# A change to a kernel

A Trainium2 kernel in raw Bass. Each change is traced through the code before it is run; then its result is given, and at the end why.

## The inputs

From the reference program:

~~~python
D_MODEL = 2048
BATCH = 1
SEQ = 256
DEPTH = 1
N_META = 16
BLOCK_Q = 128
D_MIX = D_MODEL
D_ATTN = D_MIX // 2
D_CONV = D_MIX - D_ATTN
ATTN_HEAD_DIM = 128
N_ATTN_HEADS = D_ATTN // ATTN_HEAD_DIM
CONV_GROUP_DIM = 128
N_CONV_GROUPS = D_CONV // CONV_GROUP_DIM
GROUP_DIM = 128
N_GROUPS = D_MIX // GROUP_DIM
CONV_WIDTH = 3
D_FF = -(-8 * D_MODEL // (3 * 256)) * 256
D_IN = 3 * D_ATTN + 3 * D_CONV + N_ATTN_HEADS
EPS = 1e-6
NEG = -1e30
HEAD_DIM = 128
ATTN_WIDTH = D_MODEL // 2
ATTN_HEADS = ATTN_WIDTH // HEAD_DIM
POOL_WIDTH = D_MODEL // 2
POOL_WINDOWS = (2, 4, 8, 16)
POOL_GROUPS = len(POOL_WINDOWS)
POOL_GROUP_WIDTH = POOL_WIDTH // POOL_GROUPS
DILATED_PATTERNS = ((128, 1), (512, 4), (2048, 16))
SUB_BLOCK = 128
D_FF_2 = 4 * D_MODEL
ROPE_THETA = 10000.0
LN_EPS = 1e-5
DEEPNORM_ALPHA = (2.0 * DEPTH) ** 0.25
DEEPNORM_BETA = (8.0 * DEPTH) ** -0.25
IN_WIDTH = 3 * ATTN_WIDTH + POOL_WIDTH + 2 * D_MODEL
_drawn_inputs = setup_inputs
def setup_inputs(seed=0):
    out = dict(first_inputs(seed))
    for name, value in second_inputs(seed + 1).items():
        if name != "x":
            out[name + "_2"] = value
    return out
def setup_inputs(seed=0):
    import zlib
    import numpy as np
    out = dict(_drawn_inputs(seed))
    spreads = {}
    factors = {'out_gain': 3.715,
     'norm_ffn': 5.068,
     'final_norm': 2.877,
     'pool_scale_2': 4.137,
     'ln_mix_b_2': 2.691,
     'ln_ff_b_2': 2.769}
    for name, (base, spread) in spreads.items():
        noise = np.random.default_rng([zlib.crc32(name.encode()), seed]).standard_normal(out[name].shape)
        drawn = base * np.exp(spread * noise) if base else spread * noise
        out[name] = __import__('jax').numpy.asarray(drawn.astype(out[name].dtype))
    for name, factor in factors.items():
        out[name] = (out[name] * factor).astype(out[name].dtype)
    return out
~~~

## The kernel

This version passes the check below. Parts that the changes do not touch are left out, as marked.

~~~python
from contextlib import ExitStack
import numpy as np
import concourse.bass as bass
from concourse import mybir
F32 = mybir.dt.float32
F32R = mybir.dt.float32r
I32 = mybir.dt.int32
ALU = mybir.AluOpType
ACT = mybir.ActivationFunctionType
AX_X = mybir.AxisListType.X
P = 128
D = 2048
KT = D // P
SEQ = 256
META = 16
TOK = META + SEQ
HEADS = 8
D_FF1 = 5632
D_FF2 = 8192
NEG = -1e30
RMS_EPS = 1e-6
LN_EPS = 1e-5
ALPHA = 2.0 ** 0.25
SCALE = float(P) ** -0.5
UNIT_K = 2
BLOCK = 4
UNIT = UNIT_K * BLOCK * P
RAW = 5
SPLIT = 4
OUT_BANKS = 6
HEAD_STEPS = 16
CONV_TOK = SEQ + 2
POOL_WINDOWS = (2, 4, 8, 16)
# ... lines 34 to 38 left out
REAL = slice(META, TOK)
PARAMS = {}
# ... lines 41 to 46 left out
N_PARAMS = _at
C_IDENT, C_FREQ, C_SIGN, C_RAMP = 0, P, P + 1, P + 2
C_TAIL = C_RAMP + 4 * 16
N_CONST = C_TAIL + 1
class Tile:
    def __init__(self, n, stage, j, block):
        self.n, self.stage, self.j, self.block, self.tau = n, stage, j, block, None
class Block:
    def __init__(self, stage, weight, keys, units, operand, cols, kts, tail, group):
        self.stage, self.weight, self.units, self.operand, self.cols = stage, weight, units, operand, cols
        self.kts, self.tail, self.group, self.tiles = kts, tail, group, [Tile(None, stage, j, self) for j in keys]
class Plan:
    def __init__(self):
        self.blocks, self.stream, self.steps, self.first_step = [], [], [], {}
        self.tiles, self.finish, self.first_tile, self.last_tile = [], {}, {}, {}
    def block(self, stage, weight, b, keys, n_units, operand, cols, tail=0, kt0=0, per_unit=UNIT_K, u0=0, group=0):
        units = list(range(len(self.stream), len(self.stream) + n_units))
        self.stream.extend((weight, b, u0 + u) for u in range(n_units))
        kts = [[kt0 + per_unit * u + i for i in range(per_unit)] for u in range(n_units)]
        blk = Block(stage, weight, keys, units, operand, cols, kts, tail, group)
        self.blocks.append(blk)
        for t in blk.tiles:
# ... lines 69 to 87 left out
def make_plan():
# ... lines 89 to 134 left out
    for gi, n in enumerate(GROUPS2):
# ... lines 136 to 138 left out
        for b in range(4):
            last = gi == len(GROUPS2) - 1 and b == 3
            plan.block("ff2", "w_ff2", b, range(4 * b, 4 * b + 4), n // UNIT_K, "a", "pair", tail=3 * last,
                       u0=base // UNIT_K, group=gi)
# ... lines 143 to 145 left out
    def __init__(self, eng):
        self.e, self.passed = eng, {}
    def wait_ge(self, sem, value):
        if value > self.passed.get(id(sem), 0):
            self.e.wait_ge(sem, value)
            self.passed[id(sem)] = value
def two_blocks(nc, w, tokens, params, consts, mask1, mask2, positions, out):
# ... lines 153 to 156 left out
    with ExitStack() as ctx:
        def sb(name, shape, dt=F32):
            return ctx.enter_context(nc.sbuf_tensor(name, shape, dt))
        def sem(name):
            return ctx.enter_context(nc.semaphore(name))
        ROW, PLACE = SEQ + 2, 48
        TAIL = slice(96, P)
# ... lines 164 to 199 left out
        out_bank = [ctx.enter_context(nc.psum_tensor(f"out_bank{i}", [P, 512], F32)) for i in range(OUT_BANKS)]
        side_bank = [ctx.enter_context(nc.psum_tensor(f"side_bank{i}", [P, 512], F32)) for i in range(2)]
        def part(op, kt, i, n=SEQ):
            at = PLACE + ROW * (2 * (kt % 2) + i)
            return op[:, kt // 2, at:at + n]
        def parts(op, kt, n=SEQ):
            at = PLACE + ROW * 2 * (kt % 2)
            return op[:, kt // 2, at:at + 2 * ROW].rearrange("p (i t) -> p i t", i=2)[:, :, 0:n]
        def affine_column(i, x):
            rows = b_op[:, :, PLACE:PLACE + 4 * ROW].rearrange("p m (o i t) -> p m o i t", o=2, i=2)
            return rows[:, :, :, i, SEQ + x]
        def bank_of(t):
            return out_bank[t.n % OUT_BANKS]
        def freed(t):
            return t.n + 1 - N_KEY_TILES
        def p_col(name, i):
            c = PARAMS[name] + i
            return par[:, c:c + 1]
# ... lines 218 to 281 left out
        def unit_free(u):
            if u in unit_reads:
                return unit_read, unit_reads[u]
            return tile_done, block_of[u].tiles[-1].n + 1
        hi_at, lo_at = {}, {}
        for m in range(SPLIT, len(split_unit)):
            due = last_step[split_unit[m - SPLIT]] + 1
            more = m + 1 == len(split_unit) or last_step[split_unit[m + 1 - SPLIT]] + 1 == due
            hi_at.setdefault(due, []).append(m)
            lo_at.setdefault(due if more else due + 1, []).append(m)
        hi_at.setdefault(0, []).insert(0, SPLIT - 1)
        lo_at.setdefault(1, []).insert(0, SPLIT - 1)
        def stage_tiles(*stages):
            return [t for t in plan.tiles if t.stage in stages]
# ... lines 296 to 299 left out
        N_KEY_TILES = first_tile["q", 0].n
# ... lines 301 to 314 left out
        u_tiles = stage_tiles("u")
        pool_step_of = {u_tiles[4 * (j // 4)].tau + 5 + (11 * sum(window_adds[4 * (j // 4):j + 1])) // 5: j
                        for j in range(8)}
        def head_at(step, first):
            hd, rest = divmod(step - first, HEAD_STEPS)
            return hd if rest == 0 and 0 <= hd < HEADS else None
        def tiles_at(step, part, *stages):
            for t in finish.get(step - max(0, part - 1), ()):
                if t.stage in stages and t.stage != "pool":
                    yield t
        square_step = {hd: CONV0 + 25 + HEAD_STEPS * hd for hd in range(HEADS)}
        square_step |= {HEADS + j: conv_tile["gate_b", j].tau + (7 if j == 7 else 6) for j in range(8)}
        square_order = sorted(square_step, key=lambda g: (square_step[g], g))
        square_no = {g: i for i, g in enumerate(square_order)}
        square_at = {}
        for g in square_order:
            square_at.setdefault(square_step[g], []).append(g)
        group_calls = [(CONV0 + HEAD_STEPS * 4 + 13, (0, 1, 2, 3)),
                       (conv_tile["gate_b", 3].tau + 13, (8, 9, 10, 11)),
                       (CONV0 + HEAD_STEPS * HEADS + 18, (4, 5, 6, 7)),
                       (conv_tile["gate_b", 7].tau + 13, (12, 13, 14, 15))]
        y1_order = [g for _, groups in group_calls for g in groups]
        y1_no = {g: i for i, g in enumerate(y1_order)}
        pair_at = {}
        pair_base = [0, 2, 4, 6]
        for c, (at, groups) in enumerate(group_calls):
            for x in range(0, len(groups), 2):
                pair_at[at + 4 + x * 2] = (c, pair_base[c] + x // 2, x, groups[x:x + 2])
        Q0 = start_of["q", 0]
        HEADS2 = U0 + 19
        FORGET = Q0 + 18
        SQUARE0 = 18
        RMS_AT = [(Q0, 3), (last_tile["out", 0].tau + 11, 3), (last_tile["down", 3].tau + 11, 3)]
        RMS_STARTS = [(0, P, TOK - P), (META, META + P), (META, META + P)]
        RMS_FROM = [0, META, META]
        rms_base = [0, 10, 19]
        LN_TILES = [stage_tiles("out2"), [t for t in stage_tiles("ff2") if t.block.group == 3]]
        LN_MEAN_AT = [tiles[3].tau + 9 for tiles in LN_TILES]
        AFFINE = GU0 + 40
        LN_ROWS_AT = [(LN_TILES[0][15].tau + 13, 3)]
        LAST = LN_TILES[1][15].tau
        PE_FROM, END_BANKS, BY_VECTOR = 6, (10, 11, 12, 13, 14), (3, 7, 11, 14)
        end_banks = [bank_of(LN_TILES[1][j]) for j in END_BANKS]
        def centre_step(l, j):
            if l == 0 and j >= 12:
                return LN_TILES[l][15].tau + (j - 12) + 1
            if l == 0 and j >= 4:
                return LN_TILES[l][j].tau + 4
            return LN_TILES[l][3].tau + 14 + 3 * j if j < 4 else LN_TILES[l][j].tau
        centre_at = [{}, {}]
        for l in range(2):
            for j in range(KT):
                centre_at[l].setdefault(centre_step(l, j), []).append(j)
        NORMED = start_of["ff2", 0]
        END = LAST + 6
        side_of, side_release = {}, []
        def sync_program(eng):
            s = Lane(eng)
            loaded = [0]
            def load_unit():
                m = loaded[0]
                weight, b, u = plan.stream[m]
                if m >= RAW:
                    old = m - RAW
                    if old in split_no:
                        s.wait_ge(lo_split, split_no[old] + 1)
                    else:
                        s.wait_ge(tile_done, block_of[old].tiles[-1].n + 1)
                s.e.dma_start(raw[:, m % RAW, :], w[weight][b, u]).then_inc(raw_landed[m % RAW], 16)
                loaded[0] += 1
            def load_tokens(i):
                s.e.dma_start(h[:, 2 * i:2 * i + 2, :], tokens[:, 2 * i:2 * i + 2, :]).then_inc(tokens_landed[i], 16)
            half = UNIT // 2
            weight, b, u = plan.stream[0]
            s.e.dma_start(raw[:, 0, 0:half], w[weight][b, u, :, 0:half]).then_inc(first_landed, 16)
            s.e.dma_start(raw[:, 0, half:UNIT], w[weight][b, u, :, half:UNIT]).then_inc(raw_landed[0], 16)
            loaded[0] = 1
            load_unit()
            load_tokens(1)
            load_unit()
            load_tokens(2)
            load_unit()
            load_unit()
            for i in range(3, KT // 2):
                load_tokens(i)
            s.e.dma_start(con[:, :], consts).then_inc(consts_landed, 16)
            s.e.dma_start(masks[:, 0:sum(KEYS1)], mask1).then_inc(masks_landed, 16)
            gu_units = [u for blk in plan.blocks if blk.stage == "gu" for u in blk.units]
            k2_units = [u for blk in plan.blocks if blk.stage == "k2" for u in blk.units]
            while loaded[0] < len(plan.stream):
                if loaded[0] == gu_units[14]:
                    s.wait_ge(rms_spread, 2)
                    s.e.dma_start(work[6][:, 0:SEQ].bitcast(I32), positions).then_inc(positions_landed, 16)
                if loaded[0] == k2_units[6]:
                    s.wait_ge(y_attn, HEADS)
                    s.e.dma_start(masks[:, :], mask2).then_inc(masks_landed, 16)
                load_unit()
            for i in range(KT // 2):
                by_vector = sum(j < 2 * i + 2 for j in BY_VECTOR)
                s.wait_ge(out_ready, 2 * i + 2 - by_vector)
                if by_vector:
                    s.wait_ge(out_ready_v, by_vector)
                s.e.dma_start(out[:, 2 * i:2 * i + 2, :], h[:, 2 * i:2 * i + 2, REAL]).then_inc(outputs_stored, 16)
            s.wait_ge(outputs_stored, 16 * (KT // 2))
        def tensor_program(eng):
            t_ = Lane(eng)
            def take_side(kind, key, sem_free, value):
                i = len(side_release)
                if i >= 2:
                    t_.wait_ge(*side_release[i - 2])
                side_release.append((sem_free, value))
                side_of[kind, key] = side_bank[i % 2]
                return side_bank[i % 2]
            def wait_operand(blk, kt):
                stage, g = blk.stage, blk.group
                if stage in ("k", "f", "q", "v", "conv"):
                    t_.wait_ge(in1_split, kt + 1)
                elif stage == "out":
                    t_.wait_ge(y1_split, max(y1_no[x] for x in range(kt + 1)) + 1)
                elif stage == "gu":
                    t_.wait_ge(norm_split, kt + 1)
                elif stage == "down":
                    t_.wait_ge(hidden_split, hidden_base[g] + kt + 1)
                elif stage in ("k2", "q2", "v2", "u", "gate"):
                    t_.wait_ge(norm_split, KT + kt + 1)
                elif stage == "ba":
                    t_.wait_ge(attn2_split, kt + 1)
                elif stage == "bp":
                    t_.wait_ge(bank_free, pool_tile[kt - 8].n + 1)
                elif stage == "out2":
                    t_.wait_ge(merged_split, kt + 1)
                elif stage == "ff1":
                    if g == 0:
                        t_.wait_ge(affine_split, 2)
                        t_.wait_ge(ln_split, kt + 1)
                    else:
                        t_.wait_ge(normed_split, kt + 1)
                elif stage == "ff2":
                    t_.wait_ge(ff_split, ff_base[g] + kt + 1)
            def moving(blk, cols, kt):
                if blk.operand == "a" and blk.stage not in ("k", "f", "q", "v", "conv"):
                    return part(a_late, kt, 0), part(a_late, kt, 1), parts(a_late, kt)
                if blk.operand == "a":
                    lo, hi = {"all": (0, TOK), "pair": (META, TOK), "conv": (META - 2, TOK)}[cols]
                    return a_op[:, kt, 0, lo:hi], a_op[:, kt, 1, lo:hi], a_op[:, kt, :, lo:hi]
                n = ROW if cols == "affine" else SEQ
                return part(b_op, kt, 0, n), part(b_op, kt, 1, n), parts(b_op, kt, n)
            def wait_bank(tile):
                if tile.n >= OUT_BANKS:
                    old = plan.tiles[tile.n - OUT_BANKS]
                    if old.n < N_KEY_TILES:
                        t_.wait_ge(k_copied, old.n + 1)
                    else:
                        t_.wait_ge(bank_free, freed(old))
            def first_unit(blk):
                for kt in range(UNIT_K):
                    if kt == 0:
                        t_.wait_ge(lo_first, 1)
                    else:
                        t_.wait_ge(lo_split, 1)
                    t_.wait_ge(in1_split, kt + 1)
                    a_hi, a_lo = a_op[:, kt, 0, :], a_op[:, kt, 1, :]
                    for x, tile in enumerate(blk.tiles):
                        at = kt * BLOCK * P + x * P
                        to = bank_of(tile)[:, 0:TOK]
                        wh, wl = w_hi[:, 0, at:at + P], w_lo[:, 0, at:at + P]
                        t_.e.matmul(to, wh, a_hi, start=kt == 0, stop=False, skip_group_check=True)
                        t_.e.matmul(to, wh, a_lo, start=False, stop=False, skip_group_check=True)
                        mm = t_.e.matmul(to, wl, a_hi, start=False, stop=False, skip_group_check=True)
                mm.then_inc(unit_read)
            def forget_product(blk):
                tile, slot = blk.tiles[0], split_no[blk.units[0]] % SPLIT
                to = bank_of(tile)[0:32 + HEADS, 0:TOK]
                t_.wait_ge(lo_split, split_no[blk.units[0]] + 1)
                wait_bank(tile)
                for kt in range(KT):
                    both = w_hi[:, slot, 64 * kt:64 * kt + 32 + HEADS]
                    t_.e.matmul(to, both, a_op[:, kt, 0, :], start=kt == 0, stop=False, skip_group_check=True)
                    mm = t_.e.matmul(to, both, a_op[:, kt, 1, :], start=False, stop=kt == KT - 1, skip_group_check=True)
                mm.then_inc(tile_done)
            def product_step(blk, units, x):
                tile = blk.tiles[x]
                bank = bank_of(tile)
                cols = "pair" if blk.stage == "conv" and tile.j[0] == "gate_b" else blk.cols
                width = len(blk.tiles) * P
                final = units[-1] == blk.units[-1]
                for u in units:
                    slot = split_no[u] % SPLIT
                    t_.wait_ge(lo_split, split_no[u] + 1)
                    ku = blk.kts[u - blk.units[0]]
                    for i, kt in enumerate(ku):
                        wait_operand(blk, kt)
                        a_hi, a_lo, a_both = moving(blk, cols, kt)
                        n_col = a_hi.shape[-1]
                        start = u == blk.units[0] and i == 0
                        stop = u == blk.units[-1] and i == len(ku) - 1
                        if start:
                            wait_bank(tile)
                        at = i * width + x * P
                        wh, wl = w_hi[:, slot, at:at + P], w_lo[:, slot, at:at + P]
                        if cols == "pair" and kt % 2 == 0:
                            t_.e.matmul(bank[:, :], wh, a_both, start=start, stop=False, skip_group_check=True)
                            mm = t_.e.matmul(bank[:, 0:SEQ], wl, a_hi, start=False, stop=stop, skip_group_check=True)
                        elif cols == "pair":
                            t_.e.matmul(bank[:, 0:SEQ], wl, a_hi, start=False, stop=False, skip_group_check=True)
                            mm = t_.e.matmul(bank[:, :], wh, a_both, start=False, stop=stop, skip_group_check=True)
                        else:
                            to = bank[:, 0:n_col]
                            t_.e.matmul(to, wh, a_hi, start=start, stop=False, skip_group_check=True)
                            t_.e.matmul(to, wh, a_lo, start=False, stop=False, skip_group_check=True)
                            mm = t_.e.matmul(to, wl, a_hi, start=False, stop=stop, skip_group_check=True)
                        if stop:
                            mm.then_inc(tile_done)
                        elif not final and x == len(blk.tiles) - 1 and i == len(ku) - 1:
                            mm.then_inc(unit_read)
            def pool_step(blk_units):
                for u in blk_units:
                    blk = block_of[u]
                    t_.wait_ge(raw_landed[u % RAW], 16 * (u // RAW + 1))
                    for tile in blk.tiles:
                        bank = bank_of(tile)
                        g, m = tile.j // 2, tile.j % 2
                        wait_bank(tile)
                        for kt in range(2):
                            at = (g % 2) * 512 + kt * 256 + m * P
                            t_.wait_ge(u_pooled, 3 * (2 * g + kt + 1))
                            mm = t_.e.matmul(bank[:, 0:SEQ], raw[:, u % RAW, at:at + P], ytile[:, 8 + 2 * g + kt, :],
                                             start=kt == 0, stop=kt == 1)
                        mm.then_inc(tile_done)
            def rms(step):
                for r, (at, gap) in enumerate(RMS_AT):
                    if step == at:
                        n = len(RMS_STARTS[r])
                        bank = take_side("rms_sums", r, rms_step, rms_base[r] + 1)
                        if r == 0:
                            t_.wait_ge(square1_added, KT - 1)
                            t_.wait_ge(set_up, 1)
                        else:
                            t_.wait_ge(h_summed, (KT - 1) * r)
                        for i, s in enumerate(RMS_STARTS[r]):
                            mm = t_.e.matmul(bank[:, i:i + 1], acc[:, s:s + P], ones[:, 0:1], start=True, stop=True)
                        mm.then_inc(rms_summed)
                    if step == at + 4 * gap + (r == 0):
                        n = len(RMS_STARTS[r])
                        bank = take_side("rms_spread", r, row_ready, r + 1)
                        t_.wait_ge(rms_step, rms_base[r] + 7 + n)
                        for i, s in enumerate(RMS_STARTS[r]):
                            s -= RMS_FROM[r]
                            diag = work[6 + i // 2][:, i % 2 * P:(i % 2 + 1) * P]
                            mm = t_.e.matmul(bank[:, s:s + P], ones[:, :], diag, start=True, stop=True)
                        mm.then_inc(rms_spread)
            def first_mixer(step):
                if step == FORGET + 24:
                    bank = take_side("forget", 0, c_ready, 1)
                    t_.wait_ge(forget_step, 10)
                    t_.wait_ge(consts_landed, 16)
                    for i in range(2):
                        a = META + i * P
                        mm = t_.e.transpose(bank[:, 8 * i:8 * i + 8], csum[:, a:a + P], con[H8, 0:HEADS])
                    mm.then_inc(c_turned)
                for tile in tiles_at(step, 3, "v"):
                    hd = tile.j
                    bank = take_side("v", hd, v_moved, 2 * hd + 2)
                    src = work[hd % 4]
                    t_.wait_ge(bank_free, freed(tile))
                    t_.wait_ge(consts_landed, 16)
                    for n in range(2):
                        t_.e.transpose(bank[:, n * P:(n + 1) * P], src[:, n * P:(n + 1) * P], ident)
                    t_.e.transpose(bank[:, 2 * P:3 * P], src[:, TOK - P:TOK], ident).then_inc(v_turned)
                if (hd := head_at(step, CONV0)) is not None:
                    bank = take_side("scores", hd, masked, 2 * hd + 2)
                    sel = pick[:, hd:hd + 1].to_broadcast([P, P])
                    t_.wait_ge(q_scaled, hd + 1)
                    t_.wait_ge(k_scaled, hd + 1)
                    t_.wait_ge(forget_step, 11)
                    t_.wait_ge(rows_zeroed, 1)
                    t_.wait_ge(pick_ready, 1)
                    for i, (n, o) in enumerate(zip(KEYS1, (0, KEYS1[0]))):
                        t_.e.matmul(bank[:, o:o + n], q[:, hd, i * P:(i + 1) * P], k[:, hd, 0:n], start=True, stop=False)
                        mm = t_.e.matmul(bank[:, o:o + n], sel, cneg[:, 0:n], start=False, stop=True)
                    mm.then_inc(scored)
                if (hd := head_at(step, CONV0 + 14)) is not None:
                    pr = probs[:, hd % 2, :]
                    for kt in range(2):
                        bank = take_side("probs", (hd, kt), p_moved, 3 * hd + 2 + kt)
                        t_.wait_ge(normed_p, 3 * hd + 3)
                        for i in range(2):
                            mm = t_.e.transpose(bank[:, i * P:(i + 1) * P],
                                                pr[:, i * SEQ + kt * P:i * SEQ + (kt + 1) * P], ident)
                        if kt == 0:
                            mm = t_.e.transpose(bank[:, SEQ:SEQ + P], pr[:, 2 * SEQ + META - P:2 * SEQ + META], ident)
                        mm.then_inc(p_turned)
                if (hd := head_at(step, CONV0 + 23)) is not None:
                    bank = take_side("values", hd, y_attn, hd + 1)
                    hs = slice(hd * P, (hd + 1) * P)
                    t_.wait_ge(p_moved, 3 * hd + 3)
                    t_.wait_ge(v_moved, 2 * hd + 2)
                    t_.e.matmul(bank[:, 0:SEQ], v[:, 0, hs], probs_t[:, 0:SEQ], start=True, stop=False,
                                skip_group_check=True)
                    t_.wait_ge(tails_zeroed, 2)
                    t_.e.matmul(bank[:, P:SEQ], v[:, 2, hs], probs_t2[:, :], start=False, stop=False,
                                skip_group_check=True)
                    t_.e.matmul(bank[:, 0:SEQ], v[:, 1, hs], probs_t[:, SEQ:2 * SEQ], start=False, stop=True,
                                skip_group_check=True).then_inc(attended)
                for g in square_at.get(step - 3, ()):
                    i = square_no[g]
                    bank = take_side("square", g, y_mean, i + 1)
                    t_.wait_ge(y_squared, i + 1)
                    for n in range(2):
                        mm = t_.e.matmul(bank[:, n:n + 1], square_buf[i % 2][:, n * P:(n + 1) * P], ones[:, 0:1],
                                         start=True, stop=True)
                    mm.then_inc(y_summed)
                if step - 3 in pair_at:
                    c, pair, x, groups = pair_at[step - 3]
                    bank = take_side("groups", pair, group_normed, 2 * pair + 2)
                    t_.wait_ge(group_diag, 4 * pair + 4)
                    for i in range(4):
                        diag = work[6 + i // 2][:, i % 2 * P:(i % 2 + 1) * P]
                        mm = t_.e.matmul(bank[:, i * P:(i + 1) * P], ones[:, :], diag, start=True, stop=True)
                    mm.then_inc(group_spread)
            def second_mixer(step):
                for tile in tiles_at(step, 7, "v2"):
                    hd = tile.j
                    bank = take_side("v2", hd, v2_moved, hd + 1)
                    t_.wait_ge(v2_scaled, hd + 1)
                    for n in range(2):
                        mm = t_.e.transpose(bank[:, n * P:(n + 1) * P], work[hd % 4][:, n * P:(n + 1) * P], ident)
                    mm.then_inc(v2_turned)
                if (hd := head_at(step, HEADS2)) is not None:
                    bank = take_side("scores2", hd, masked2, hd + 1)
                    t_.wait_ge(roped, HEADS + hd + 1)
                    for i, (n, o) in enumerate(zip(KEYS2, (0, KEYS2[0]))):
                        mm = t_.e.matmul(bank[:, o:o + n], q[:, hd, i * P:(i + 1) * P], k[:, hd, 0:n],
                                         start=True, stop=True)
                    mm.then_inc(scored2)
                if (hd := head_at(step, HEADS2 + 16)) is not None:
                    bank = take_side("probs2", hd, p_moved2, hd + 1)
                    t_.wait_ge(normed_p2, 5 * hd + 5)
                    for a in (0, P, 2 * P):
                        mm = t_.e.transpose(bank[:, a:a + P], probs[:, hd % 2, a:a + P], ident)
                    mm.then_inc(p_turned2)
                if (hd := head_at(step, HEADS2 + 25)) is not None:
                    bank = take_side("values2", hd, attn2_split, hd + 1)
                    hs = slice(hd * P, (hd + 1) * P)
                    t_.wait_ge(p_moved2, hd + 1)
                    t_.wait_ge(v2_moved, hd + 1)
                    t_.e.matmul(bank[:, 0:SEQ], v[:, 0, hs], probs_t[:, 0:SEQ], start=True, stop=False,
                                skip_group_check=True)
                    t_.e.matmul(bank[:, P:SEQ], v[:, 1, hs], probs_t[:, SEQ:3 * P], start=False, stop=True,
                                skip_group_check=True).then_inc(attended2)
            def layer_norm(step):
                for l in range(2):
                    if step == LN_MEAN_AT[l]:
                        bank = take_side("ln_mean", l, ln_shift, l + 1)
                        t_.wait_ge(ln_first, 2 * l + 1)
                        t_.wait_ge(ln_summed, 31 * l + 3)
                        t_.e.matmul(bank[:, 0:SEQ], ones[:, :], acc[:, REAL], start=True, stop=True).then_inc(ln_mean)
                    if l == 1:
                        end_sums(step)
                        continue
                    at, gap = LN_ROWS_AT[l]
                    if step == at:
                        bank = take_side("ln_total", l, ln_step, 14 * l + 1)
                        t_.wait_ge(ln_summed, 31 * l + 31)
                        t_.wait_ge(ln_centred, KT * (l + 1))
                        t_.wait_ge(ln_squared, KT * (l + 1))
                        for i in range(2):
                            s = META + i * P
                            t_.e.matmul(bank[:, i:i + 1], acc[:, s:s + P], ones[:, 0:1], start=True, stop=False)
                            t_.e.matmul(bank[:, i:i + 1], h[:, KT - 1, s:s + P], ones[:, 0:1], start=False, stop=True)
                        last = work[(KT - 1) % 3]
                        for i in range(2):
                            t_.e.matmul(bank[:, 2 + i:3 + i], acc2[:, i * P:(i + 1) * P], ones[:, 0:1],
                                        start=True, stop=False)
                            mm = t_.e.matmul(bank[:, 2 + i:3 + i], last[:, i * P:(i + 1) * P], ones[:, 0:1],
                                             start=False, stop=True)
                        mm.then_inc(ln_total)
                    if step == at + 4 * gap:
                        b1 = take_side("ln_row", l, row_ready, 4 + l)
                        t_.wait_ge(ln_step, 14 * l + 11)
                        for i in range(2):
                            mm = t_.e.matmul(b1[:, i * P:(i + 1) * P], ones[:, :], work[4][:, i * P:(i + 1) * P],
                                             start=True, stop=True)
                        mm.then_inc(ln_spread)
                        b2 = take_side("ln_shift", l, ln_row, l + 1)
                        t_.wait_ge(ln_step, 14 * l + 14)
                        for i in range(2):
                            mm = t_.e.matmul(b2[:, i * P:(i + 1) * P], ones[:, :], work[5][:, i * P:(i + 1) * P],
                                             start=True, stop=True)
                        mm.then_inc(ln_spread)
            def end_sums(step):
                last = work[(KT - 1) % 3]
                if step == LAST + 1:
                    t_.wait_ge(ln_summed, 61)
                    bank = take_side("end_sums", 0, end_mean, 1)
                    t_.e.matmul(bank[:, 0:SEQ], ones[:, :], acc[:, REAL], start=True, stop=False)
                    bank = take_side("end_sums", 1, end_step, 2)
                    t_.wait_ge(ln_summed, 62)
                    for i in range(2):
                        t_.e.matmul(bank[:, i:i + 1], acc2[:, i * P:(i + 1) * P], ones[:, 0:1], start=i == 0, stop=False,
                                    skip_group_check=True)
# ... lines 716 to 731 left out
                def tiles(n):
                    lo = PE_FROM + 2 * n
                    t_.wait_ge(bank_free, freed(LN_TILES[1][END_BANKS[n]]))
                    t_.wait_ge(ln_centred, KT + lo + 2 if lo + 2 < KT else 2 * KT)
                    t_.e.matmul(end_banks[n][:, :], ident, h[:, lo:lo + 2, REAL], start=True, stop=False)
                def less_mean(n):
                    t_.wait_ge(end_mean, 1)
                    t_.e.matmul(end_banks[n][:, :], ident, shift[:, :].unsqueeze(1).to_broadcast([P, 2, SEQ]),
                                start=False, stop=True).then_inc(end_by_pe)
# ... lines 741 to 772 left out
        def scalar_program(eng):
            a = Lane(eng)
            def split_hi(m):
                u = split_unit[m]
                a.wait_ge(raw_landed[u % RAW], 16 * (u // RAW + 1))
                if m >= SPLIT:
                    a.wait_ge(*unit_free(split_unit[m - SPLIT]))
                a.e.copy(w_hi[:, m % SPLIT, :], raw[:, u % RAW, :]).then_inc(hi_split)
            def first_operand(kt):
                a.wait_ge(tokens_landed[kt // 2], 16)
                a.wait_ge(params_landed, 16)
                a.e.activation(a_op[:, kt, 0, :], h[:, kt, :], ACT.Copy, scale=p_col("norm_mix", kt)).then_inc(in1_hi)
            def first_square(kt):
                a.wait_ge(tokens_landed[kt // 2], 16)
                if kt == 0:
                    a.e.activation(acc[:, :], h[:, 0, :], ACT.Square).then_inc(square1_act)
                else:
                    if kt > 2:
                        a.wait_ge(square1_added, kt - 2)
                    a.e.activation(work[6 + (kt - 1) % 2][:, :], h[:, kt, :], ACT.Square).then_inc(square1_act)
            def copy_half(tile, y):
                a.wait_ge(tile_done, tile.n + 1)
                a.e.copy(y, bank_of(tile)[:, SEQ:2 * SEQ]).then_inc(half_copied)
# ... lines 796 to 1019 left out
            def ln_square(l, j):
                hr = h[:, j, REAL]
                a.wait_ge(ln_centred, KT * l + j + 1)
                if j == 0:
                    a.e.activation(acc2[:, :], hr, ACT.Square).then_inc(ln_squared)
                else:
                    if j >= 4:
                        a.wait_ge(ln_summed, 31 * l + 3 + 2 * (j - 3))
                    a.e.activation(work[j % 3][:, 0:SEQ], hr, ACT.Square).then_inc(ln_squared)
                if l == 0:
                    a.wait_ge(tile_done, last_tile["bp", 3].n + 1)
                    a.e.activation(part(b_op, j, 0), hr, ACT.Copy, scale=p_col("ln_mix_g", j)).then_inc(ln_hi)
            def second_ffn(step):
# ... lines 1033 to 1040 left out
                j, rest = divmod(step - (NORMED + 1), 5)
                if rest == 0 and 0 <= j < KT:
                    a.wait_ge(res_done, j + 1)
                    a.wait_ge(tile_done, last_tile["ff1", 0].n + 1)
                    a.e.copy(part(b_op, j, 0), h[:, j, REAL]).then_inc(normed_hi)
                j, rest = divmod(step - (FF0 + 39), 5)
                if rest == 0 and 0 <= j < KT:
                    a.wait_ge(res_shifted, j + 1)
                    a.e.activation(h[:, j, REAL], h[:, j, REAL], ACT.Identity, scale=p_col("ln_mix_g", j),
# ... lines 1050 to 1163 left out
        def vector_program(eng):
            v_ = Lane(eng)
            def split_lo(m):
                u = split_unit[m]
                v_.wait_ge(hi_split, m + 1)
                if u == f_unit:
                    high = w_hi[:, m % SPLIT, :].rearrange("p (k c) -> p k c", c=64)[:, :, 32:32 + HEADS]
                    whole = raw[:, u % RAW, :].rearrange("p (k c) -> p k c", c=64)[:, :, 32:32 + HEADS]
                    v_.e.tensor_tensor(high, whole, high.bitcast(F32), ALU.subtract).then_inc(lo_split)
                    return
                v_.e.tensor_tensor(w_lo[:, m % SPLIT, :], raw[:, u % RAW, :], w_hi[:, m % SPLIT, :].bitcast(F32),
                                   ALU.subtract).then_inc(lo_split)
            def first_operand(kt):
                v_.wait_ge(in1_hi, kt + 1)
                v_.e.scalar_tensor_tensor(a_op[:, kt, 1, :], h[:, kt, :], p_col("norm_mix", kt),
                                          a_op[:, kt, 0, :].bitcast(F32), ALU.mult, ALU.subtract).then_inc(in1_split)
            def add_square(kt):
                v_.wait_ge(square1_act, kt + 1)
                if kt > 1:
                    v_.wait_ge(square1_added, kt - 1)
                v_.e.tensor_tensor(acc[:, :], acc[:, :], work[6 + (kt - 1) % 2][:, :], ALU.add).then_inc(square1_added)
            def join(tile, y):
                v_.wait_ge(half_copied, joined_no[tile.n] + 1)
                v_.e.tensor_tensor(y, y, bank_of(tile)[:, 0:SEQ], ALU.add).then_inc(bank_free)
            def into_h(tile, first_scale=None):
                hr, bank, i = h[:, tile.j, REAL], bank_of(tile), added_no[tile.n]
                v_.wait_ge(tile_done, tile.n + 1)
                if first_scale is None:
                    v_.e.tensor_tensor(hr, hr, bank[:, 0:SEQ], ALU.add).then_inc(half_added)
                else:
                    v_.e.scalar_tensor_tensor(hr, hr, first_scale, bank[:, 0:SEQ], ALU.mult, ALU.add).then_inc(half_added)
                v_.wait_ge(half_added, i + 1)
                v_.e.tensor_tensor(hr, hr, bank[:, SEQ:2 * SEQ], ALU.add).then_inc(bank_free)
            def polish(ms, y, z, sem_, value):
                v_.wait_ge(sem_, value)
                v_.e.tensor_tensor(z, y, y, ALU.mult).then_inc(sem_)
                v_.wait_ge(sem_, value + 1)
                v_.e.tensor_tensor(z, z, ms, ALU.mult).then_inc(sem_)
                v_.wait_ge(sem_, value + 2)
                v_.e.tensor_scalar(z, z, -0.5, 1.5, ALU.mult, ALU.add).then_inc(sem_)
                v_.wait_ge(sem_, value + 3)
                v_.e.tensor_tensor(y, y, z, ALU.mult).then_inc(sem_)
# ... lines 1206 to 1228 left out
            def first_mixer(step):
                j, rest = divmod(step - (Q0 + 14), 2)
                if rest == 0 and 0 <= j < HEADS:
                    v_.wait_ge(row_ready, 1)
                    v_.wait_ge(k_copied, k_tile[j].n + 1)
# ... lines 1234 to 1348 left out
            def convolution(step):
                for tile in tiles_at(step, 3, "conv"):
                    what, j = tile.j
                    if what == "h":
                        y, u = work[2 + j % 2], work[j % 2][:, 0:SEQ]
                        v_.wait_ge(gated_c, j + 1)
                        v_.e.tensor_scalar(u, y[:, 0:SEQ], p_col("conv_w", j), None, ALU.mult).then_inc(conv_done)
                        for tap in (1, 2):
                            v_.wait_ge(conv_done, 3 * j + tap)
                            v_.e.scalar_tensor_tensor(u, y[:, tap:tap + SEQ], p_col("conv_w", 8 * tap + j), u,
                                                      ALU.mult, ALU.add).then_inc(conv_done)
# ... lines 1360 to 1374 left out
            def norm_operand(step):
                for r, stage, group, gain in ((1, "out", 0, "norm_ffn"), (2, "down", 3, "final_norm")):
                    for tile in tiles_at(step, 2, stage):
                        if tile.block.group == group:
                            j = tile.j
                            v_.wait_ge(norm_hi, KT * (r - 1) + j + 1)
                            v_.e.scalar_tensor_tensor(part(a_late, j, 1), h[:, j, REAL], p_col(gain, j),
                                                      part(a_late, j, 0).bitcast(F32), ALU.mult,
                                                      ALU.subtract).then_inc(norm_split)
# ... lines 1384 to 1431 left out
            def rope(step):
# ... lines 1433 to 1444 left out
                j, rest = divmod(step - V20, 3)
                if rest == 0 and 0 <= j < KT:
                    v_.wait_ge(row_ready, 3)
                    v_.wait_ge(h_squared, 2 * KT)
# ... lines 1449 to 1528 left out
            def split_merged(j, src):
                v_.wait_ge(merged_hi, j + 1)
                v_.e.tensor_tensor(part(a_late, j, 1), src, part(a_late, j, 0).bitcast(F32),
                                   ALU.subtract).then_inc(merged_split)
            def centre(l, j):
                hr = h[:, j, REAL]
                v_.wait_ge(ln_shift, l + 1)
                v_.wait_ge(bank_free, freed(LN_TILES[l][j]))
                v_.e.tensor_tensor(hr, hr, shift[:, :], ALU.subtract).then_inc(ln_centred)
                if j == 0:
                    v_.wait_ge(ln_centred, KT * l + 1)
                    v_.e.tensor_copy(acc[:, REAL], hr).then_inc(ln_first)
            def layer_norm(step):
# ... lines 1542 to 1548 left out
                for l in range(2):
                    for j in centre_at[l].get(step - 1, ()):
                        if l == 0 and j == 0:
                            split_centred(j)
                    for j in centre_at[l].get(step - 2, ()):
                        if l == 0 and j > 0:
                            split_centred(j)
                        if 4 <= j < (12 if l else KT - 1):
# ... lines 1557 to 1599 left out
            def split_centred(j):
                v_.wait_ge(ln_hi, j + 1)
                v_.e.scalar_tensor_tensor(part(b_op, j, 1), h[:, j, REAL], p_col("ln_mix_g", j),
                                          part(b_op, j, 0).bitcast(F32), ALU.mult, ALU.subtract).then_inc(ln_split)
            def second_ffn(step):
# ... lines 1605 to 1623 left out
                j, rest = divmod(step - (NORMED + 2), 5)
                if rest == 0 and 0 <= j < KT:
                    v_.wait_ge(normed_hi, j + 1)
                    v_.e.tensor_tensor(part(b_op, j, 1), h[:, j, REAL], part(b_op, j, 0).bitcast(F32),
                                       ALU.subtract).then_inc(normed_split)
                for first, sem_, at in ((FF0 + 36, res_scaled, 0), (FF0 + 37, res_shifted, 1)):
                    j, rest = divmod(step - first, 5)
                    if rest == 0 and 0 <= j < KT:
                        hr = h[:, j, REAL]
                        if at == 0:
# ... lines 1634 to 1646 left out
                def centre_piece(lo, hi):
                    part = h[:, lo:hi, REAL]
                    v_.wait_ge(end_mean, 1)
                    v_.wait_ge(ln_summed, 62)
                    v_.e.tensor_tensor(part, part, shift[:, :].unsqueeze(1).to_broadcast([P, hi - lo, SEQ]),
                                       ALU.add).then_inc(end_centred)
# ... lines 1653 to 1693 left out
            def evict(step):
                for tile in finish.get(step, ()):
# ... lines 1696 to 1724 left out
                    elif tile.stage == "ff2":
                        if tile.block.group == 0:
                            v_.wait_ge(res_done, tile.j + 1)
                        into_h(tile, ALPHA if tile.block.group == 0 else None)
                    elif tile.stage == "ff1" and tile.block.group > 0:
                        join(tile, work[tile.j % 4][:, 0:SEQ])
                    elif tile.stage == "ff1":
# ... lines 1732 to 1774 left out
        def pool_program(eng):
# ... lines 1776 to 1794 left out
            def h_squares(step):
                for r, stage, group in ((1, "out", 0), (2, "down", 3)):
                    for tile in tiles_at(step, 2, stage):
                        if tile.block.group == group and tile.j > 0:
                            j = tile.j
                            g.wait_ge(h_squared, KT * (r - 1) + j + 1)
                            if j > 1:
                                g.wait_ge(h_summed, (KT - 1) * (r - 1) + j - 1)
                            g.e.tensor_tensor(acc[:, REAL], acc[:, REAL], square_buf[j % 2][:, :],
                                              ALU.add).then_inc(h_summed)
# ... lines 1805 to 1857 left out
            def layer_norm(step):
                for l in range(2):
                    for tile in tiles_at(step, 1, "out2" if l == 0 else "ff2"):
                        j = tile.j
                        if (l == 0 or tile.block.group == 3) and 1 <= j < 4:
                            g.wait_ge(bank_free, freed(tile))
                            g.wait_ge(ln_first, 2 * l + 1)
# ... lines 1865 to 1867 left out
                    for j in centre_at[l].get(step - 1, ()):
                        if 1 <= j < 4 or l == 1 and 12 <= j < KT - 1:
                            n = 31 * l + 3 + 2 * (j - 1)
                            g.wait_ge(ln_first, 2 * l + 2)
# ... lines 1872 to 1876 left out
            def second_ffn(step):
                for tile in tiles_at(step, 1, "ff1"):
                    if tile.block.group == 0:
                        y = work[tile.j % 4][:, 0:SEQ]
                        g.wait_ge(ff_step, 2 * tile.j + 2)
                        g.e.tensor_tensor(y, y, y, ALU.mult).then_inc(ff_squared)
# ... lines 1883 to 1899 left out
def pack_weight(m, tiles=None):
    rows, cols = m.shape
    m = m.reshape(rows // (UNIT_K * P), UNIT_K, P, cols // P, P)
    if tiles is not None:
        m = m[:, :, :, tiles, :]
    m = m.reshape(rows // (UNIT_K * P), UNIT_K, P, cols // (BLOCK * P), BLOCK * P)
    m = m.transpose(3, 0, 2, 1, 4)
    return np.ascontiguousarray(m).reshape(m.shape[0], m.shape[1], P, UNIT)
def feature_columns(vec):
    return vec.reshape(-1, P).T
# ... lines 1910 to 1930 left out
def kernel(**inputs):
# ... lines 1932 to 1965 left out
    params = np.zeros((P, N_PARAMS), np.float32)
    def put(name, cols):
        params[0:cols.shape[0], PARAMS[name]:PARAMS[name] + cols.shape[1]] = cols
    put("norm_mix", feature_columns(a["norm_mix"][0]))
    put("out_gain", feature_columns(a["out_gain"][0]))
# ... lines 1971 to 1986 left out
    aps = {n: nc.dram_tensor(n, x.shape, mybir.dt.from_np(x.dtype), kind="ExternalInput").ap()
           for n, x in arrays.items()}
    out = nc.dram_tensor("out", (P, KT, SEQ), F32, kind="ExternalOutput").ap()
# ... lines 1990 to 1995 left out
~~~

## The check

Each version is built for the chip and then run in the instruction-level simulator with its race detector on. The run must end, and the outputs must be finite and agree with the reference within bounds. A version can fail by a data race, a semaphore race, a deadlock, NaN or inf, wrong values, a read of memory that it has not written, or a refusal by the build. The simulator fills memory that was never written with NaN and refuses most reads of bytes that still belong to an earlier tile. The race detector takes semaphore waits and drains, with what follows from them, as order. Queue order serves between TensorE's matmuls and transposes, except in the row-tile case below; on another engine it does not order a compute instruction's write after an earlier compute instruction's read, whatever the distance. It also counts as data races, when nothing orders them, two engines on one PSUM bank and 32-partition quadrant, reads included; two matmuls from different row tiles of one tiling mode into one bank and quadrant; and two Pool instructions in which different Q7 cores both read or both write the same 16 partitions, the cores being counted from each operand's start partition. A wait on an engine's compute instruction covers its earlier compute instructions. Most reads of SBUF or PSUM bytes last written under another tensor's name are refused, padding included.

## Change 1, to the kernel above

~~~diff
--- before.py
+++ after.py
@@ -512,7 +512,7 @@
                             wait_bank(tile)
                         at = i * width + x * P
                         wh, wl = w_hi[:, slot, at:at + P], w_lo[:, slot, at:at + P]
-                        if cols == "pair" and kt % 2 == 0:
+                        if cols == "pair" and kt % 2:
                             t_.e.matmul(bank[:, :], wh, a_both, start=start, stop=False, skip_group_check=True)
                             mm = t_.e.matmul(bank[:, 0:SEQ], wl, a_hi, start=False, stop=stop, skip_group_check=True)
                         elif cols == "pair":
~~~

### Trace

1. The diff has one hunk, in `product_step`. The test choosing between the two `cols == "pair"` orders changes from `kt % 2 == 0` to `kt % 2`. It touches the `out_bank` PSUM banks, the start and stop flags of pair tiles, and the order of `wh`/`a_both` and `wl`/`a_hi`. Semaphores, shapes and indices stay as written.

2. Which k-tiles take which branch? Before, even kt issued `wh × a_both` over `bank[:, :]` with `start=start`, then `wl × a_hi` over `bank[:, 0:SEQ]`. Odd kt issued `wl` first with `start=False`, then the full-width product with `stop=stop`. Now even kt takes the second form and odd kt the first.

3. Where does `start` become true? `start = u == blk.units[0] and i == 0`. `Plan.block` builds `kts = [[kt0 + per_unit * u + i ...]]`. For ff2 the printed call leaves kt0=0 and per_unit=2, so u0 gives kt 0,1, a middle unit kt 6,7, and the last of a group of n k-tiles n-2,n-1. Start is therefore true only at kt=0, which is even.

4. What does kt=0 issue now? `wait_bank(tile)` still runs. Then comes the elif branch: `matmul(bank[:, 0:SEQ], wl, a_hi, start=False, stop=False)` followed by `matmul(bank[:, :], wh, a_both, start=False, stop=stop)`. The variable `start` is used by neither. At kt=1 the if branch passes `start=start`, but i=1 makes it False. No matmul of an ff2 tile carries start.

5. Does something else clear the written bits first? The Trainium skill's PSUM page says only TensorE instructions change the bits, a first matmul with the start flag clears them over the bank and written quadrants, and one without it adds where the bit is set. Vector and Scalar evictions such as `into_h` only read the bank. `bank_of(t)` is `out_bank[t.n % 6]`, so tile n inherits the bank of tile n-6.

6. By hand for ff2: a tile n writes all 512 columns and sets those bits. Tile n+6, if it is also a pair tile, begins with bits set and adds to the finished sum of tile n. `into_h` then adds `bank[:, 0:SEQ]` and `bank[:, SEQ:2 * SEQ]` into h, including the older tile's sums. With 16 ff2 tiles per group, tiles j=6 onward of one group inherit those of j=0 onward. The 15th pair takes two older generations. The error is of the size of the result itself.

7. The conv tiles with `tile.j[0] == "gate_b"` are also forced to `"pair"`. Their block's units come from left-out lines of `make_plan`, yet if their kt starts at 0 they lose start in the same way. Tiles with other cols keep `start=start` in the else branch and are sound.

8. Does a fault come earlier as never-written memory? The key tiles in `first_unit` use `start=kt == 0` over 128 partitions and columns 0:272, clearing the whole bank's bits, so columns 272:512 would be overwritten by a later startless write. The forget tile covers only 40 partitions, hence two quadrants; its place among the banks is in a left-out part of `make_plan`. Whether some bank meets a startless write before any full start cannot be formed from the printed lines; with eight k tiles over six banks it is unlikely.

9. Could the stop flag cause a refusal? At the last odd kt, `stop` now falls on `bank[:, 0:SEQ]` only. The PSUM page says that flag has no observable effect, and these matmuls pass `skip_group_check=True`. `mm` is still the last matmul issued, and `mm.then_inc(tile_done)` follows it; matmuls complete in program order, so readers stay covered.

10. Operands and waits: `wait_operand` precedes both forms, `lo_split` covers the slot, and `unit_read` is incremented on the last issued matmul of the unit. Counts are the same, so no race or deadlock arises. The shapes of both forms already occurred at the other parity.

11. Could the stale sums turn into inf? Each inherited term is a finite product sum, accumulated over a bounded number of tiles, with norms between layers. Squaring in `second_ffn` enlarges them, but fp32 leaves ample room. The left-out exponentials are not visible.

12. Weighing: the lost start at kt=0 is certain on every schedule and corrupts h through `into_h`. NaN from an uncleared quadrant is only possible. The forecast is a run that ends with finite, wrong outputs.

Verdict before the run: it gives wrong values (chance of passing: 2 in 100).

### Result

The version read memory that it had not written, or went out of bounds.

~~~text
RuntimeError: Attempt to read data for psum tensor out_bank4 (id: 5) accessed memory that's partially uninitialized
~~~

## Trying a fix

Step 4 found the fault: no matmul at kt=0 carries `start`. Step 8's doubted early form is the likely one in `out_bank4` (id 5), whose earlier user is unprinted. A repair must open each pair tile with a full-width `start`; the test supplies it, other parities staying swapped.

~~~diff
--- before.py
+++ after.py
@@ -513,5 +513,5 @@
                         at = i * width + x * P
                         wh, wl = w_hi[:, slot, at:at + P], w_lo[:, slot, at:at + P]
-                        if cols == "pair" and kt % 2:
+                        if cols == "pair" and (start or kt % 2):
                             t_.e.matmul(bank[:, :], wh, a_both, start=start, stop=False, skip_group_check=True)
                             mm = t_.e.matmul(bank[:, 0:SEQ], wl, a_hi, start=False, stop=stop, skip_group_check=True)
~~~

The first k-tile of every pair tile again writes all 512 columns with `start`, so nothing inherits old bits or reads unwritten columns. Later even k-tiles keep the swapped order and only add. The last odd k-tile puts `stop` on the narrow matmul, as `values2` already does with a narrower last write, and `mm` stays the last matmul issued. Semaphore counts are unchanged; the summation order differs only by rounding. Chance of passing: 95 in 100.

The patched version passed the check.

The run confirms that restoring the start flag cures the fault; the patched version was not run on a chip. It gives up the swapped order on each pair tile's opening k-tile only. "A repair must open each pair tile with a full-width `start`" is too strong: by the zero-region rule, `start=start` on the narrow matmul would also clear the bank, untested here. That the "early form" is what happened in `out_bank4` rests on left-out lines.

## Why change 1 failed

The rule that decides the case is on the PSUM page of the Trainium skill: the start flag clears the written bits over the whole bank in the quadrants written, and a matmul without it adds wherever a bit is still set. Before the change the opening k-tile, being even, took the branch that passes `start=start`, so neither old sums nor unwritten memory could enter a pair tile.

Without the flag, a tile depends on what the bank's earlier user wrote and which bits it left. Some printed users write only part of a bank: `first_unit` fills 272 of 512 columns, and `forget_product` 40 partitions. Which earlier user of `out_bank4` mattered, and whether a matmul or an eviction made the refused read, is not shown.

A chip would be harmed: columns whose bits are set would keep the older tile's sums under the new ones.

The trace in hindsight. Steps 2 to 4 hold and found the lost start. Step 8 came to the kind of failure that the run shows and dismissed it as "unlikely". Its ground, eight k tiles over six banks, does not settle the order of the tiles, which stands in left-out lines, nor show that all partitions and columns of each bank had been written. Its remark that clear bits lead to an overwrite agrees with the skill page; the same step's forget tile, which reaches only two quadrants, left the question open. Step 12 then ranked wrong values above this refusal.

Step 6 traced `ff2`, a late stage, although the first pair tile in a bank meets the fault first. Its count is also too narrow: tiles j = 0 to 5 take over their banks without a start as well, so the older sums need not begin within the group. Those wrong values would be a further effect of the same fault; the message does not show how far the run had come.

To carry over. When a change moves or removes the `start` of a PSUM group, take the earliest tile in each bank that it touches and compare the columns and partitions written and cleared before it with those that the first startless matmul covers, before forecasting merely wrong sums.
